# A change to a kernel

A Trainium2 kernel in Tile. Each change is traced through the code before it is run; then its result is given, and at the end why.

## The inputs

From the reference program:

~~~python
D_MODEL = 1024
BATCH = 1
SEQ = 256
DEPTH = 2
N_RET_HEADS = 4
RET_QK_DIM = D_MODEL // N_RET_HEADS
RET_V_DIM = 2 * RET_QK_DIM
RET_QK_TOTAL = N_RET_HEADS * RET_QK_DIM
RET_V_TOTAL = N_RET_HEADS * RET_V_DIM
RET_IN_WIDTH = 2 * RET_QK_TOTAL + 2 * RET_V_TOTAL
RET_CHUNK = 128
ROPE_BASE = 10000.0
POOL_WINDOWS = (2, 4, 8, 16)
POOL_GROUPS = len(POOL_WINDOWS)
POOL_GROUP_WIDTH = D_MODEL // POOL_GROUPS
D_FF = ((8 * D_MODEL // 3 + 255) // 256) * 256
N_EXPERTS = 8
TOP_K = 2
D_FF_EXPERT = 7 * D_MODEL // 2
MOE_BLOCK = 256
N_MOD = 6
EPS = 1e-6
N_A = (DEPTH + 1) // 2
N_B = DEPTH // 2
kernel_name = 'hybrid_retention_pool_moe_adaln'
_drawn_inputs = setup_inputs
def setup_inputs(seed: int = 0) -> dict:
    key = jax.random.key(seed)
    ks = jax.random.split(key, 24)
    f32 = jnp.float32
    nrm = lambda k, shape, s: jax.random.normal(k, shape, f32) * s
    D = D_MODEL
    return {
        'x': nrm(ks[0], (BATCH, SEQ, D), 1.0),
        'c': nrm(ks[1], (BATCH, D), 1.0),
        'ada_w': nrm(ks[2], (DEPTH, D, N_MOD * D), 0.5 * D ** -0.5),
        'ada_b': nrm(ks[3], (DEPTH, N_MOD * D), 0.01),
        'norm_gain': 1.0 + nrm(ks[4], (DEPTH, 2, D), 0.05),
        'ret_w_in': nrm(ks[5], (N_A, D, RET_IN_WIDTH), D ** -0.5),
        'ret_gn_gain': 1.0 + nrm(ks[6], (N_A, RET_V_TOTAL), 0.05),
        'ret_w_out': nrm(ks[7], (N_A, RET_V_TOTAL, D), RET_V_TOTAL ** -0.5),
        'ffn_w_gate': nrm(ks[8], (N_A, D, D_FF), D ** -0.5),
        'ffn_w_up': nrm(ks[9], (N_A, D, D_FF), D ** -0.5),
        'ffn_w_down': nrm(ks[10], (N_A, D_FF, D), D_FF ** -0.5),
        'pool_w': nrm(ks[11], (N_B, POOL_GROUPS, POOL_GROUP_WIDTH, POOL_GROUP_WIDTH), POOL_GROUP_WIDTH ** -0.5),
        'pool_b': nrm(ks[12], (N_B, POOL_GROUPS, POOL_GROUP_WIDTH), 0.01),
        'pool_scale': 1.0 + nrm(ks[13], (N_B, D), 0.1),
        'moe_router': nrm(ks[14], (N_B, D, N_EXPERTS), D ** -0.5),
        'moe_w_gate': nrm(ks[15], (N_B, N_EXPERTS, D, D_FF_EXPERT), D ** -0.5),
        'moe_w_up': nrm(ks[16], (N_B, N_EXPERTS, D, D_FF_EXPERT), D ** -0.5),
        'moe_w_down': nrm(ks[17], (N_B, N_EXPERTS, D_FF_EXPERT, D), D_FF_EXPERT ** -0.5),
        'final_norm_gain': 1.0 + nrm(ks[18], (D,), 0.05),
    }
def setup_inputs(seed=0):
    import zlib
    import numpy as np
    out = dict(_drawn_inputs(seed))
    spreads = {}
    factors = {'ada_b': 3.062, 'ret_gn_gain': 5.315, 'pool_b': 23.048, 'pool_scale': 2.676}
    for name, (base, spread) in spreads.items():
        noise = np.random.default_rng([zlib.crc32(name.encode()), seed]).standard_normal(out[name].shape)
        drawn = base * np.exp(spread * noise) if base else spread * noise
        out[name] = __import__('jax').numpy.asarray(drawn.astype(out[name].dtype))
    for name, factor in factors.items():
        out[name] = (out[name] * factor).astype(out[name].dtype)
    return out
~~~

## The kernel

This version passes the check below. Parts that the changes do not touch are left out, as marked.

~~~python
import math
from collections import deque
from contextlib import ExitStack, contextmanager, nullcontext
import concourse.bass as bass
import concourse.tile as tile
from concourse import mybir
from concourse.bass import ds
from concourse._compat import with_exitstack
F = mybir.dt.float32
R = mybir.dt.float32r
I32 = mybir.dt.int32
AF = mybir.ActivationFunctionType
# ... lines 13 to 15 left out
SP = mybir.EngineType.SP
P = 128
D = 1024
KD = D // P
T = 256
TB = T // P
EPS = 1e-6
NH = 4
DV = 512
DFF = 2816
NFB = DFF // 256
NE = 8
DFE = 3584
NJ = DFE // 512
WINDOWS = (2, 4, 8, 16)
C_GAIN, C_ADAB, C_PB, C_PS, C_FG, C_GN, C_RT = 0, 32, 128, 136, 144, 152, 168
N_COLS = C_RT + 64
K_ID, K_TRI, K_IOTA, K_LOW, K_DM = 0, 128, 256, 384, 448
K_CS = K_DM + NH * 384
K_BAND = K_CS + 2 * TB * P
N_CONST = K_BAND + 4 * 384
W_FIRST = (8, 4, 0, 2)
W_REST = (5, 9, 1, 3, 6, 10, 7, 11)
N_RAW, N_SPL, N_E8, N_OHT = 6, 3, 4, 4
HALF = P // 2
N_WIDE = 3
WIDE = tuple(0 < p <= N_WIDE for p in range(NE))
_wide = iter([(p, j) for p in range(1, N_WIDE + 1) for j in range(NJ)])
# ... lines 44 to 51 stand in the diff
    nc = tc.nc
    cst = ctx.enter_context(tc.tile_pool(name="cst", bufs=1))
    act = ctx.enter_context(tc.tile_pool(name="act", bufs=1))
    sm = ctx.enter_context(tc.tile_pool(name="sm", bufs=3))
    psA = ctx.enter_context(tc.tile_pool(name="psA", bufs=6, space=PSUM))
    psT = ctx.enter_context(tc.tile_pool(name="psT", bufs=2, space=PSUM))
    def bank():
        return psA.tile([P, 512], F, tag="a", name="bank")
    def tbank():
        return psT.tile([P, 512], F, tag="t", name="tbank")
    def buf(tag, shape, bufs=1, dt=F, name=None):
        return act.tile([P] + shape, dt, tag=tag, name=name or tag, bufs=bufs)
    def w2(shape, name, dt=F):
        return buf("w2", shape, 4, dt, name)
    c1 = act.tile([1, D], F, tag="g_row", name="c1", bufs=1)
    nc.sync.dma_start(c1, c_row)
    xs = cst.tile([P, TB, D], F, name="xs")
    for b in range(TB):
        nc.sync.dma_start(xs[:, b], x[b * P:(b + 1) * P, :])
    kp = cst.tile([P, K_DM], F, name="kp")
    ident = kp[:, K_ID:K_ID + P]
    col = cst.tile([P, N_COLS], F, name="col")
    nc.sync.dma_start(ident, const[:, K_ID:K_ID + P])
    ada_first = act.tile([P, 2048], F, tag="raw", name="raw", bufs=N_RAW)
    nc.sync.dma_start(ada_first, ada_0[0])
    nc.sync.dma_start(col, cols)
# ... lines 78 to 81 left out
    nc.vector.tensor_add(fold, ident[:, 0:HALF], ident[:, HALF:P])
    cb = buf("cb", [2048])[:, :D]
    silu_c = nc.scalar.activation(c1, c1, AF.Silu)
    for h in range(2):
        ps = tbank()
        nc.tensor.matmul(ps, one[0:1].to_broadcast([1, P]), c1[:, 512 * h:512 * (h + 1)], start=True, stop=True)
        nc.vector.tensor_copy(cb[:, 512 * h:512 * (h + 1)], ps)
    def split(hi, lo, src):
        return nc.scalar.activation(hi, src, AF.Copy), nc.vector.tensor_sub(lo, src, hi.bitcast(F))
    @contextmanager
    def behind(*instructions):
        with ExitStack() as s:
            for i in instructions:
# ... lines 95 to 100 stand in the diff
            ring.append((tag, bufs, uses - 1))
        t = buf(tag, [2048], bufs, name="raw")
        n = 1024 if in_halves else 2048
        for c in range(0, 2048, n):
            nc.sync.dma_start(t[:, c:c + n], src[:, c:c + n])
        return t
    def weights(src, step=2048, held=((), (), (), ()), in_halves=False):
# ... lines 108 to 115 stand in the diff
                    splits.append(split(hi[:, strip], lo[:, strip], t[:, strip]))
            parts.append((hi, lo))
        def at(c, n=512):
            hi, lo = parts[c // 2048]
            return hi[:, c % 2048:c % 2048 + n], lo[:, c % 2048:c % 2048 + n]
        at.splits = splits
        return at
    def mm3(ps, xh, xl, wh, wl, start, stop):
        nc.tensor.matmul(ps, xh, wh, start=start, stop=False)
        nc.tensor.matmul(ps, xh, wl, start=False, stop=False)
        nc.tensor.matmul(ps, xl, wh, start=False, stop=stop)
    mod = cst.tile([P, 96], F, name="mod")
    def ada_sums(src, ms, w=None):
        if w is None:
            w = load(src)
        for s, m in zip((w[:, :D], w[:, D:]), ms):
            nc.vector.scalar_tensor_tensor(s, s, 1.0, cb, op0=ALU.mult, op1=ALU.mult, accum_out=mod[:, m:m + 1])
    ada_done = 0
    def ada_next(n):
        nonlocal ada_done
        for _ in range(n):
            if ada_done < 40:
# ... lines 138 to 140 left out
                if m % 8 == 6:
                    s = slice(m - 6, m + 2)
                    nc.vector.tensor_add(mod[:, s], mod[:, s], col[:, C_ADAB + m - 6:C_ADAB + m + 2])
    def mcol(l, m):
        return mod[:, 48 * l + 8 * m:48 * l + 8 * m + 8]
    def row_to(ps, cols4):
        for i in range(4):
            nc.tensor.transpose(ps[:, i * P:(i + 1) * P], cols4[:, i:i + 1].to_broadcast([P, P]), ident)
    def row(r, cols8, bank_of=None):
        for h in range(0, KD, 4):
            ps = (bank_of or tbank)()
            row_to(ps, cols8[:, h:h + 4])
            nc.scalar.activation(r[:, h * P:(h + 4) * P], ps, AF.Copy)
        return r
    def gain_of(l, i):
        c = C_GAIN + (2 * l + i) * KD
        return col[:, c:c + KD]
    def acol(l, s, gain):
        a = cst.tile([P, KD], F, name=f"acol{l}{s}")
        nc.vector.scalar_tensor_tensor(a, mcol(l, s + 1), 1.0, gain, op0=ALU.add, op1=ALU.mult)
        return a
    def rstd_of(ss, scale, n=1):
        v = sm.tile([P, n], F, tag="var", name="var")
        nc.vector.tensor_scalar(v, ss, scale, EPS, op0=ALU.mult, op1=ALU.add)
        s = sm.tile([P, n], F, tag="sd", name="sd")
        root = nc.scalar.activation(s, v, AF.Sqrt)
# ... lines 167 to 169 left out
    def norm_scale(b, junk):
        ss = sm.tile([P, 2], F, tag="ss", name="ss")
        v = sm.tile([P, 1], F, tag="var", name="var")
        for n in range(2):
            c = slice(512 * n, 512 * (n + 1))
            nc.scalar.activation(junk(n), xs[:, b, c], AF.Square, scale=D ** -0.5, accum_out=ss[:, n:n + 1])
            if n == 0:
                nc.vector.tensor_scalar(v, ss[:, 0:1], EPS, None, op0=ALU.add)
        s = sm.tile([P, 1], F, tag="sd", name="sd")
        root = nc.scalar.activation(s, ss[:, 1:2], AF.Sqrt, bias=v)
# ... lines 180 to 182 left out
    def table(func, after):
        t = sm.tile([P, 1], F, tag="tab", name="tab")
        nc.scalar.activation(t, after, func, scale=0.0)
    def normed(xn, b):
        rs, root = norm_scale(b, lambda n: xn[:, b, 512 * n:512 * (n + 1)])
        return root, nc.vector.tensor_scalar_mul(xn[:, b], xs[:, b], rs), rs
    def hT_parts():
        return buf("T_h", [KD, T], dt=R), buf("T_l", [KD, T], dt=R)
    def mod_f(vector, out, ps, a, s, k):
        if vector:
            nc.vector.tensor_scalar(out, ps, a[:, k:k + 1], s[:, k:k + 1], op0=ALU.mult, op1=ALU.add)
        else:
            nc.scalar.activation(out, ps, AF.Identity, scale=a[:, k:k + 1], bias=s[:, k:k + 1])
    def mod_T(hi, lo, ps, a, s, k, vector=False):
        t = w2([ps.shape[1]], "hT_f")
        mod_f(vector, t, ps, a, s, k)
        return split(hi, lo, t)
    def transpose4(src):
        ps = tbank()
        for i in range(4):
            nc.tensor.transpose(ps[:, i * P:(i + 1) * P], src[:, i * P:(i + 1) * P], ident)
        return ps
    def tok(b):
        return slice(b * P, (b + 1) * P)
    with behind(silu_c):
        table(AF.Sqrt, one)
    xn = buf("a8", [TB, D], 2, name="xn")
# ... lines 210 to 213 left out
    xT = buf("e8", [KD, T], N_E8, name="xT")
    for b in range(TB):
        for g in range(0, KD, 4):
            ps = transpose4(xn[:, b, g * P:(g + 4) * P])
            nc.scalar.activation(xT[:, g:g + 4, tok(b)], ps.rearrange("p (c t) -> p c t", c=4), AF.Copy)
    scale1 = cst.tile([P, KD], F, name="scale1")
    nc.vector.tensor_scalar(scale1, col[:, C_ADAB + 8:C_ADAB + 16], 1.0, None, op0=ALU.add)
    first = [[tbank() for _ in range(TB)]] + [[bank() for _ in range(TB)] for _ in range(3)]
    for k in range(KD):
        ada_sums(ada_0[k], (k, 8 + k), None if k else ada_first)
        nc.scalar.activation(mod[:, k:k + 1], mod[:, k:k + 1], AF.Identity, bias=col[:, C_ADAB + k:C_ADAB + k + 1])
        nc.vector.scalar_tensor_tensor(a1[:, k:k + 1], mod[:, 8 + k:9 + k], scale1[:, k:k + 1], gain_of(0, 0)[:, k:k + 1],
                                       op0=ALU.add, op1=ALU.mult)
        h_k = mod_T(hh[:, k], hl[:, k], xT[:, k], a1, mod, k)
        at = weights(w_0[k], 1024, held=((), h_k))
        for f in range(4):
            wh, wl = at(512 * f)
            for b in range(TB):
                mm3(first[f][b], hh[:, k, tok(b)], hl[:, k, tok(b)], wh, wl, k == 0, k == KD - 1)
    kd = buf("kd", [K_BAND - K_DM])
    nc.sync.dma_start(kd, const[:, K_DM:K_BAND])
    nc.sync.dma_start(kp[:, P:K_DM], const[:, P:K_DM])
    def rotary(pss):
        for b in range(TB):
            c0 = K_CS - K_DM + 2 * P * b
            cs = kd[:, c0:c0 + 2 * P].rearrange("p (s o d) -> p s o d", s=2, o=1)
            psv = pss[b].rearrange("p (a d) -> p a d", d=P)
            pc = w2([2, 2, P], "rot_c")
            qs = w2([2, 2, P], "rot_s")
            for d, i in ((pc, 0), (qs, 1)):
                nc.vector.tensor_mul(d.rearrange("p h s d -> p (h s) d"), psv, cs[:, i].to_broadcast([P, 4, P]))
            o = w2([2, 2, P], "rot_o")
# ... lines 246 to 248 left out
            yield b, ps.rearrange("p (c t) -> p c t", c=4)
    def win_done(f, pss, st):
        if f < 4:
            if f < 2:
                st["qk"] = buf("qk", [2, 4, T])
            d = st["qk"][:, f // 2]
            for b, ps in rotary(pss):
                nc.scalar.activation(d[:, :, tok(b)], ps, AF.Copy)
        else:
            h = f % 4
            if f"vy{h}" not in st:
                st[f"vy{h}"] = buf("a8", [2, TB, DV], 2)
            for b in range(TB):
                if f < 8:
                    nc.scalar.activation(st[f"vy{h}"][:, 0, b], pss[b], AF.Copy)
                else:
                    nc.scalar.activation(st[f"vy{h}"][:, 1, b], pss[b], AF.Silu)
    def scores(h, st):
        ps = tbank()
        i0 = 2 * (h % 2)
        q, k = st["qk"][:, 0], st["qk"][:, 1]
        for i in (i0, i0 + 1):
            nc.tensor.matmul(ps[:, 0:256], k[:, i, 0:P], q[:, i, :], start=(i == i0), stop=(i > i0))
        for i in (i0, i0 + 1):
            nc.tensor.matmul(ps[:, 256:384], k[:, i, P:T], q[:, i, P:T], start=(i == i0), stop=(i > i0))
        s = st[f"s{h}"] = buf("dT", [384], 2, name="sT")
        nc.vector.tensor_mul(s, ps[:, 0:384], kd[:, 384 * h:384 * (h + 1)])
    def attend(h, st):
# ... lines 277 to 290 left out
        rs, _ = rstd_of(mv[:, :, 1], 1.0, TB)
        for b in range(TB):
            nc.scalar.activation(y[:, b], y[:, b], AF.Copy, scale=rs[:, b:b + 1])
            ps = transpose4(y[:, b])
            for i in range(4):
                gain = col[:, C_GN + 4 * h + i:C_GN + 4 * h + i + 1]
                p1, hi = ps[:, i * P:(i + 1) * P], yT[:, 0, i, tok(b)]
# ... lines 298 to 305 left out
    st = {}
# ... lines 307 to 310 left out
    after = {0: [(attend, 0)], 2: [(attend, 1)], 4: [(scores, 2), (scores, 3)], 6: [(attend, 2)], 7: [(attend, 3)]}
    for i, f in enumerate(W_REST):
        at = weights(w_in[i])
# ... lines 314 to 324 left out
    for h in range(NH):
        yT = st[f"yT{h}"]
        at = weights(w_out[h])
        last = h == NH - 1
        steps = [(i, b) for i in range(4) for b in range(TB)]
        if last:
            steps = [(i, b) for b in range(TB) for i in range(4)]
# ... lines 332 to 342 left out
    for b in range(TB):
        root, scaled, _ = normed(xn, b)
# ... lines 345 to 349 left out
        else:
            with behind(root):
                table(AF.Silu, xs[:, b, 0:1])
        for g in range(0, KD, 4):
            ps = transpose4(xn[:, b, g * P:(g + 4) * P])
            for i in range(4):
                k = g + i
                h_done = mod_T(hh[:, k, tok(b)], hl[:, k, tok(b)], ps[:, i * P:(i + 1) * P], a, mcol(0, 3), k, i % 2)
    acc = [[bank() for _ in range(2)] for _ in range(TB)]
    def ffn_T(hd):
        ps = tbank().rearrange("p (c t) -> p c t", c=2)
        for b in range(TB):
            for c in range(2):
                nc.tensor.transpose(ps[:, c, tok(b)], hd[:, b, c * P:(c + 1) * P], ident)
        th = buf("dT", [2, 2, T], 2, R, name="dT")
        split(th[:, 0], th[:, 1], ps)
        return th
    def gu_block(j, hd_before):
        at = weights(f_gu[j], **{} if j else dict(step=1024, held=(early, early, late, late)))
        hd = w2([TB, 256], "ffn_h")
        pss = [bank() for _ in range(TB)]
        th = None
        steps = [(b, k) for b in range(TB) for k in range(KD)] if j == 0 else [(b, k) for k in range(KD) for b in range(TB)]
        for i, (b, k) in enumerate(steps):
            if i == 8 and j:
                th = ffn_T(hd_before)
            wh, wl = at(512 * k)
            mm3(pss[b], hh[:, k, tok(b)], hl[:, k, tok(b)], wh, wl, k == 0, k == KD - 1)
        for b in range(TB):
            sg = w2([256], "sg")
            nc.scalar.activation(sg, pss[b][:, 0:256], AF.Silu)
            nc.vector.tensor_mul(hd[:, b], pss[b][:, 256:512], sg)
        return hd, th
    def down_weights(j):
        return weights(f_dn[:, 2048 * j:2048 * (j + 1)])
    def down_block(j, at, th, c, b):
        for n in range(2):
            wh, wl = at(1024 * c + 512 * n)
            mm3(acc[b][n], th[:, 0, c, tok(b)], th[:, 1, c, tok(b)], wh, wl, j == 0 and c == 0, j == NFB - 1 and c == 1)
    hd = None
    for j in range(NFB):
        hd, th = gu_block(j, hd)
        if 0 < j < NFB - 1:
            at = down_weights(j - 1)
            for c in range(2):
                for b in range(TB):
                    down_block(j - 1, at, th, c, b)
        with behind(*h_done):
            ada_next(ADA_F[j])
        if j == 7:
            g_row = row(buf("g_row", [D]), mcol(0, 5))
            gs = cst.tile([P, KD], F, name="gs")
            nc.vector.tensor_mul(gs, mcol(1, 2), col[:, C_PS:C_PS + KD])
            gsb = cst.tile([P, KD], F, name="gsb")
            nc.vector.tensor_mul(gsb, gs, col[:, C_PB:C_PB + KD])
            r = buf("qk", [2, D], name="pool_rows")
            gs_row, gsb_row = row(r[:, 0], gs), row(r[:, 1], gsb)
            a_p, s_p = acol(1, 0, gain_of(1, 0)), mcol(1, 0)
        if j == 9:
            assert ada_done == 40
            a_m, s_m = acol(1, 3, gain_of(1, 1)), mcol(1, 3)
            rt0 = col[:, C_RT:C_RT + NE * KD].rearrange("p (k e) -> p k e", e=NE)
            rt = cst.tile([P, KD, NE], F, name="rt")
            nc.vector.tensor_mul(rt, rt0, a_m.rearrange("p (k o) -> p k o", o=1).to_broadcast([P, KD, NE]))
            ps = tbank()
# ... lines 415 to 419 left out
    table(AF.Sqrt, hd[:, 1, 0:1])
    last = [(NFB - 2, down_weights(NFB - 2), th)]
    kb = buf("cb", [2048], name="kb")[:, :N_CONST - K_BAND]
    nc.sync.dma_start(kb, const[:, K_BAND:N_CONST])
    wp = load(pool_w)
# ... lines 425 to 428 left out
    last.append((NFB - 1, down_weights(NFB - 1), ffn_T(hd)))
    for b in range(TB):
        for j, at, th in last:
            for c in range(2):
                down_block(j, at, th, c, b)
    xn = buf("T_l", [TB, D], name="xn_p")
    hT = buf("a8", [TB, KD, P], 2, name="hT_p")
    hw = buf("kd", [TB, D], name="hw")
    for b in range(TB):
# ... lines 438 to 440 left out
        nc.vector.tensor_add(xs[:, b], xs[:, b], gsb_row)
    ring.append(ring.popleft())
    r = buf("raw", [2, D], N_RAW, name="m_rows")
    am_row, sm_row = row(r[:, 0], a_m, bank), row(r[:, 1], s_m, bank)
    xm = buf("T_h", [TB, D], name="xm")
    xT = []
    def turn_xs(b):
        xT.append(buf("dT", [KD, P], 2, name="xT_r"))
        for g in range(0, KD, 4):
            ps = transpose4(xs[:, b, g * P:(g + 4) * P])
# ... lines 451 to 453 left out
            else:
                nc.scalar.activation(d, ps.rearrange("p (c t) -> p c t", c=4), AF.Copy)
    def band(ps, n, rows, src, start, stop):
        for i in range(2):
            g = 2 * n + i
            nc.tensor.matmul(ps[:, 256 * i:256 * (i + 1)], kb[:, 384 * g:384 * (g + 1)][:, rows],
                             src[:, 256 * g:256 * (g + 1)], start=(start and i == 0), stop=(stop and i == 1))
    for b in range(TB):
        pooled = [bank() for _ in range(2)]
# ... lines 463 to 466 left out
        if b:
            for n in range(2):
                band(pooled[n], n, slice(2 * P, 3 * P), hw[:, 0], True, False)
            turn_xs(0)
        for n in range(2):
            ps = bank()
# ... lines 473 to 477 left out
            nc.scalar.activation(hw[:, b, 512 * n:512 * (n + 1)], ps, AF.Copy)
        for n in range(2):
            band(pooled[n], n, slice(b * P, (b + 1) * P), hw[:, b], b == 0, True)
            c = slice(512 * n, 512 * (n + 1))
            nc.vector.tensor_add(xs[:, b, c], xs[:, b, c], pooled[n])
            nc.vector.tensor_mul(xm[:, b, c], xs[:, b, c], am_row[:, c])
    lg = cst.tile([P, TB, NE], F, name="lg")
    turn_xs(1)
    for b in range(TB):
        rs, root = norm_scale(b, lambda n: w2([512], "junk"))
        ps = tbank()
        for k in range(KD):
            nc.tensor.matmul(ps[:, 0:NE], xT[b][:, k], rt[:, k], start=(k == 0), stop=(k == KD - 1))
        nc.vector.scalar_tensor_tensor(lg[:, b], ps[:, 0:NE], rs, lg0, op0=ALU.mult, op1=ALU.add)
        if b == 0:
            for c in (slice(0, 512), slice(512, 1024)):
                nc.vector.scalar_tensor_tensor(xm[:, b, c], xm[:, b, c], rs, sm_row[:, c], op0=ALU.mult, op1=ALU.add)
# ... lines 495 to 498 left out
    above = buf("oh", [TB, NE, 2, NE], name="above")
    gt, eq = above[:, :, :, 0], above[:, :, :, 1]
    low = kp[:, K_LOW:K_LOW + 64].rearrange("p (o e j) -> p o e j", o=1, e=NE).to_broadcast([P, TB, NE, NE])
    nc.vector.tensor_tensor(eq, lg_j, lg_e, op=ALU.is_equal)
    nc.vector.tensor_tensor(gt, lg_j, lg_e, op=ALU.is_gt)
    nc.vector.tensor_mul(eq, eq, low)
    sel = small([TB, NE], "sel")
    nc.vector.tensor_reduce(sel, above.rearrange("p b e i j -> p b e (i j)"), axis=AX.X, op=ALU.add)
# ... lines 507 to 538 stand in the diff
    nc.tensor.matmul(ps[:, 8:16], tri, sel[:, 1], start=True, stop=False)
    nc.tensor.matmul(ps[:, 8:16], ones, sel[:, 0], start=False, stop=True)
    slot = small([TB, NE], "slot")
    nc.vector.tensor_copy(slot, ps[:, 0:16].rearrange("p (b e) -> p b e", b=TB))
    iota = kp[:, K_IOTA:K_IOTA + P]
    def gating():
        mx = small([TB], "mx")
        nc.vector.tensor_reduce(mx, lg, axis=AX.X, op=ALU.max)
        gate = small([TB, NE], "gate")
        bc = lambda a: a.rearrange("p (b o) -> p b o", o=1).to_broadcast([P, TB, NE])
        nc.vector.tensor_sub(gate, lg, bc(mx))
        nc.scalar.activation(gate, gate, AF.Exp)
        nc.vector.tensor_mul(gate, gate, sel)
        den = small([TB], "den")
        nc.vector.tensor_reduce(den, gate, axis=AX.X, op=ALU.add)
# ... lines 554 to 565 stand in the diff
        tmp = buf("oh", [4 * N * N], name="tmp")
        over = tmp[:, 0:2 * N * N].rearrange("p (e i j) -> p e i j", e=N, i=2)
        nc.vector.tensor_tensor(over[:, :, 1], cj, ce, op=ALU.is_equal)
        nc.vector.tensor_tensor(over[:, :, 0], cj, ce, op=ALU.is_gt)
        lower = kp[:, K_LOW:K_LOW + 64].rearrange("p (e j) -> p e j", e=NE)[:, 1:, 1:]
# ... lines 571 to 576 stand in the diff
        part = tmp[:, 3 * N * N:].rearrange("p (r e) -> p r e", r=N)
        def take(a, out):
            nc.vector.tensor_mul(part, at, a.rearrange("p (o e) -> p o e", o=1).to_broadcast([P, N, N]))
            nc.vector.tensor_reduce(out, part, axis=AX.X, op=ALU.add)
        place = small([N], "place")
# ... lines 582 to 593 stand in the diff
        nc.vector.tensor_scalar(room[:, 1:], room[:, 1:], float(HALF), None, op0=ALU.add)
        more = small([NE], "more")
        nc.vector.tensor_sub(more, cnt, room)
        most = small([1], "most")
        nc.vector.tensor_reduce(most, more, axis=AX.X, op=ALU.max)
# ... lines 599 to 605 stand in the diff
            if narrow:
                nc.vector.tensor_scalar(oh[:, b].rearrange("p (o s) -> p o s", o=2),
                                        iota[:, 0:HALF].rearrange("p (o s) -> p o s", o=1).to_broadcast([P, 2, HALF]),
                                        slots[b], sels[b], op0=ALU.is_equal, op1=ALU.mult)
            else:
# ... lines 611 to 640 stand in the diff
    def up(at, xe, narrow=False):
        ps = bank()
        for k in range(KD):
            wh, wl = at(512 * k)
            if narrow:
                mm2(ps, xe[:, k], wh, wl, k == 0, k == KD - 1)
# ... lines 647 to 655 stand in the diff
    def moe_T(hd):
# ... lines 657 to 663 stand in the diff
        return t
    def fold_T(gu):
        ps = tbank().rearrange("p (g c t) -> p g c t", g=2, c=4)
        for i, a in enumerate(gu):
            for c in range(4):
                nc.tensor.matmul(ps[:, i, c], a[:, c * P:(c + 1) * P], fold, start=True, stop=True)
        sg = w2([4, HALF], "sg_n")
# ... lines 671 to 679 stand in the diff
                wh, wl = at(1024 * c + 512 * n)
                if narrow:
# ... lines 682 to 705 stand in the diff
    ready = {0: prepare(xe_of(0), pick(slot, 0), pick(sel, 0), True)}
# ... lines 707 to 782 stand in the diff
            rs, _ = norm_scale(b, lambda n: o[:, 512 * n:512 * (n + 1)])
            for c in (slice(0, 512), slice(512, 1024)):
                nc.vector.scalar_tensor_tensor(o[:, c], xs[:, b, c], rs, f_row[:, c], op0=ALU.mult, op1=ALU.mult)
                nc.sync.dma_start(out[b * P:(b + 1) * P, c], o[:, c])
    finish()
    most = nc.values_load(most_i[0:1, 0:1], min_val=0, max_val=T,
                          skip_runtime_bounds_check_because="a count of 256 tokens at most")
    with tc.If(most > 0):
        slot2 = cst.tile([P, TB, NE], F, name="slot2")
        nc.vector.tensor_sub(slot2, slot, room.rearrange("p (o e) -> p o e", o=1).to_broadcast([P, TB, NE]))
        with tc.For_i(0, NE, 1) as e:
            se = sm.tile([P, TB, 1], F, tag="slot_e", name="slot_e")
            nc.vector.tensor_copy(se, slot2[:, :, ds(e, 1)])
            ge = sm.tile([P, TB, 1], F, tag="gate_e", name="gate_e")
            nc.vector.tensor_copy(ge, gate[:, :, ds(e, 1)])
            sl = sm.tile([P, TB, 1], F, tag="sel_e", name="sel_e")
            nc.vector.tensor_copy(sl, sel[:, :, ds(e, 1)])
            xe, ohT, steps = prepare(buf("a8", [2, KD, P], 2, R, name="xe"), [se[:, b] for b in range(TB)],
                                     [sl[:, b] for b in range(TB)])
            for step in steps:
                step()
# ... lines 804 to 812 stand in the diff
    import numpy as np
    f32 = np.float32
    k = np.zeros((P, N_CONST), f32)
    k[:, K_ID:K_ID + P] = np.eye(P)
    k[:, K_TRI:K_TRI + P] = np.triu(np.ones((P, P)), 1)
    k[:, K_IOTA:K_IOTA + P] = np.arange(P)
    k[:, K_LOW:K_LOW + 64] = np.tril(np.ones((NE, NE)), -1).reshape(1, 64)
    t = np.arange(T)
    for g, w in enumerate(WINDOWS):
        m = ((t[None, :] >= t[:, None]) & (t[None, :] - t[:, None] < w)) / np.minimum(t + 1, w)[None, :].astype(np.float64)
        m = m - np.eye(T)
# ... lines 824 to 834 left out
    half = 128
    inv = f32(10000.0) ** (-np.arange(half, dtype=f32) / f32(half))
# ... lines 837 to 842 left out
def _layout(i):
    import numpy as np
    A = {n: np.asarray(a) for n, a in i.items()}
    def cols(a):
        return np.ascontiguousarray(a.reshape(-1, P).T)
# ... lines 848 to 850 left out
    r = {"x": A["x"].reshape(T, D)}
# ... lines 852 to 854 left out
    r["c_row"] = A["c"].reshape(1, D)
    r["const"] = _constants()
    w = A["ada_w"].transpose(0, 2, 1).reshape(96, P, D)
    r["ada_0"] = w[:16].reshape(2, KD, P, D).transpose(1, 2, 0, 3).reshape(KD, P, 2048)
    r["ada"] = w[16:].reshape(40, 2, P, D).transpose(0, 2, 1, 3).reshape(40, P, 2048)
# ... lines 860 to 862 left out
    r["w_out"] = A["ret_w_out"][0].reshape(4, 4, P, D).transpose(0, 2, 1, 3).reshape(4, P, 4096)
    r["f_gu"] = np.concatenate([tiles(A[n][0], 256) for n in ("ffn_w_gate", "ffn_w_up")], 3).reshape(NFB, P, 4096)
    r["f_dn"] = A["ffn_w_down"][0].reshape(22, P, D).transpose(1, 0, 2).reshape(P, 22 * D)
    r["pool_w"] = A["pool_w"][0].reshape(4, 2, P, 256).transpose(2, 0, 1, 3).reshape(P, 2048)
    for n, s in (("m_g", "moe_w_gate"), ("m_u", "moe_w_up")):
        r[n] = A[s][0].reshape(NE, KD, P, NJ, 512).transpose(0, 3, 2, 1, 4).reshape(NE * NJ * P, 4096)
    r["m_d"] = A["moe_w_down"][0].reshape(NE, NJ, 4, P, D).transpose(0, 1, 3, 2, 4).reshape(NE * NJ * P, 4096)
    return {n: np.ascontiguousarray(a) for n, a in r.items()}
def kernel(**inputs):
# ... lines 872 to 875 left out
    for name, a in _layout(inputs).items():
        arrays[f"in_{name}_dram"] = a
        args.append(nc.dram_tensor(f"in_{name}_dram", a.shape, mybir.dt.from_np(a.dtype), kind="ExternalInput").ap())
    args.append(nc.dram_tensor("out_0_dram", (T, D), F, kind="ExternalOutput").ap())
# ... lines 880 to 882 left out
    return r.results[0]["out_0_dram"].reshape(1, T, D)
~~~

## The check

Each version is built for the chip and then run in the instruction-level simulator with its race detector on. The run must end, and the outputs must be finite and agree with the reference within bounds. A version can fail by a data race, a semaphore race, a deadlock, NaN or inf, wrong values, a read of memory that it has not written, or a refusal by the build. The simulator fills memory that was never written with NaN and refuses most reads of bytes that still belong to an earlier tile. Tile gives a tile its slot at its first write; tiles of one tag take their slots in the order in which the code first writes them, while other ready work may be reordered; a deadlock over slots is found when the kernel is built.

## Change 1, to the kernel above

~~~diff
--- before.py
+++ after.py
@@ -44,8 +44,11 @@
 _narrow = iter([(p, j) for p in range(N_WIDE + 1, NE) for j in range(NJ)])
 BLOCKS = [(0, j) for j in range(NJ)] + [next(_wide if t % 7 in (0, 2, 4) else _narrow) for t in range(7 * NJ)]
 assert len(set(BLOCKS)) == NE * NJ and BLOCKS[-1] == (NE - 1, NJ - 1)
+PROGRAM = [("d", BLOCKS[i - 2]) if what == "d" else (what, BLOCKS[i]) for i in range(NE * NJ + 2) for what in "gud"
+           if (i > 1 if what == "d" else i < NE * NJ)]
+AHEAD = 4
 ALWAYS = math.inf
-SPARE = ((8, "a8", 2, 2), (11, "kd", 1, 3), (12, "qk", 1, 10), (12, "cb", 1, ALWAYS), (9, "T_l", 1, ALWAYS))
+SPARE = ((8, "a8", 2, 2), (11, "kd", 1, 3))
 ADA_B, ADA_O, ADA_F = (1, 1, 1, 1, 1, 1, 1, 1), (3, 3, 0, 0), (0, 0, 4, 4, 3, 3, 3, 3, 3, 3, 0)
 @with_exitstack
 def trunk(ctx, tc, x, cols, c_row, const, ada_0, ada, w_0, w_in, w_out, f_gu, f_dn, pool_w, m_g, m_u, m_d, out):
@@ -95,6 +98,11 @@
                 s.enter_context(tc.issue_after(i.ins))
             yield
     ring = deque([("raw", N_RAW, ALWAYS)] * N_RAW)
+    halves = deque([("w_hi", "w_lo", N_SPL)] * N_SPL)
+    def halves_of():
+        tag_hi, tag_lo, bufs = halves[0]
+        halves.rotate(-1)
+        return buf(tag_hi, [2048], bufs, R, name="w_hi"), buf(tag_lo, [2048], bufs, R, name="w_lo")
     def load(src, in_halves=False):
         tag, bufs, uses = ring.popleft()
         if uses > 1:
@@ -108,8 +116,7 @@
         parts, splits = [], []
         for h in range(0, src.shape[1], 2048):
             t = load(src[:, h:h + 2048], in_halves)
-            hi = buf("w_hi", [2048], N_SPL, R)
-            lo = buf("w_lo", [2048], N_SPL, R)
+            hi, lo = halves_of()
             for c in range(0, 2048, step):
                 strip = slice(c, c + step)
                 with behind(*held[len(splits)]):
@@ -507,32 +514,36 @@
     chosen = nc.vector.tensor_scalar(sel, sel, 2.0, None, op0=ALU.is_lt)
     for c in (slice(0, 512), slice(512, 1024)):
         nc.vector.scalar_tensor_tensor(xm[:, 1, c], xm[:, 1, c], rs, sm_row[:, c], op0=ALU.mult, op1=ALU.add)
-    n_blocks = NE * NJ
     expert = [0] + [None] * (NE - 1)
     def sources():
-        def rows(a, i):
-            p, j = BLOCKS[i]
-            if p == 0:
-                return a[j * P:(j + 1) * P, :]
-            if expert[p] is None:
-                expert[p] = nc.values_load(place_i[0:1, p - 1:p], engines=[SP], min_val=1, max_val=NE - 1,
+        for what, (p, j) in PROGRAM:
+            a = dict(g=m_g, u=m_u, d=m_d)[what]
+            if p and expert[p] is None:
+                expert[p] = nc.values_load(known[0][0:1, p - 1:p], engines=[SP], min_val=1, max_val=NE - 1,
                                            skip_runtime_bounds_check_because="a permutation of 1 to 7")
-            return a[ds((expert[p] * NJ + j) * P, P), :]
-        for i in range(n_blocks + 2):
-            if i < n_blocks:
-                yield rows(m_g, i)
-                yield rows(m_u, i)
-            if i > 1:
-                yield rows(m_d, i - 2)
-    srcs = sources()
+            rows = a[ds((expert[p] * NJ + j) * P, P), :] if p else a[j * P:(j + 1) * P, :]
+            for h in range(2):
+                yield rows[:, 2048 * h:2048 * (h + 1)]
+    halves.append(("cb", "T_l", 1))
     once = [ring[i][:2] + (1,) for i in range(2)]
     ring.rotate(-2)
     for place, *spare in SPARE:
         ring.insert(place, tuple(spare))
     ring.extendleft(reversed(once))
-    ps = tbank()
-    for _ in range(2):
-        nc.tensor.matmul(ps, ident, xs[:, 1, 0:512], start=True, stop=True)
+    feed, stream = sources(), deque()
+    def fetch(step=2048):
+        src = next(feed, None)
+        if src is not None:
+            t, (hi, lo) = load(src), halves_of()
+            for c in range(0, 2048, step):
+                split(hi[:, c:c + step], lo[:, c:c + step], t[:, c:c + step])
+            stream.append((hi, lo))
+    def next_weights():
+        pair = [stream.popleft() for _ in range(2)]
+        def at(c, n=512):
+            hi, lo = pair[c // 2048]
+            return hi[:, c % 2048:c % 2048 + n], lo[:, c % 2048:c % 2048 + n]
+        return at
     ps = tbank()
     tri = kp[:, K_TRI:K_TRI + P]
     nc.tensor.matmul(ps[:, 0:8], tri, sel[:, 0], start=True, stop=True)
@@ -554,12 +565,13 @@
         nc.vector.reciprocal(den, den)
         nc.vector.tensor_mul(gate, gate, bc(den))
         return gate, row(buf("g_row", [D], name="g2_row"), mcol(1, 5))
-    def ordering():
+    def ordering(known):
         N = NE - 1
         ps = tbank()
         for b in range(TB):
             nc.tensor.matmul(ps[:, 0:NE], ones, sel[:, b], start=(b == 0), stop=(b == TB - 1))
         cnt = small([NE], "cnt")
+        yield
         nc.vector.tensor_copy(cnt, ps[:, 0:NE])
         cj = cnt[:, 1:].rearrange("p (o j) -> p o j", o=1).to_broadcast([P, N, N])
         ce = cnt[:, 1:].rearrange("p (e o) -> p e o", o=1).to_broadcast([P, N, N])
@@ -571,6 +583,7 @@
         nc.vector.tensor_mul(over[:, :, 1], over[:, :, 1], lower)
         rank = small([N], "rank")
         nc.vector.tensor_reduce(rank, over.rearrange("p e i j -> p e (i j)"), axis=AX.X, op=ALU.add)
+        yield
         at = tmp[:, 2 * N * N:3 * N * N].rearrange("p (r e) -> p r e", r=N)
         nc.vector.tensor_tensor(at, rank.rearrange("p (o e) -> p o e", o=1).to_broadcast([P, N, N]),
                                 iota[:, 0:N].rearrange("p (r o) -> p r o", o=1).to_broadcast([P, N, N]), op=ALU.is_equal)
@@ -582,12 +595,14 @@
         take(iota[:, 1:NE], place)
         place_i = cst.tile([P, N], I32, name="place_i")
         nc.vector.tensor_copy(place_i, place)
+        yield
         placed = []
         for name, a in (("slot", slot), ("sel", sel), ("gate", gate)):
             t = small([TB, N], name + "_p")
             for b in range(TB):
                 take(a[:, b, 1:], t[:, b])
             placed.append(t)
+            yield
         room = small([NE], "room")
         nc.vector.memset(room[:, 0:1], float(HALF))
         nc.vector.tensor_scalar(room[:, 1:], rank, float(N_WIDE), float(HALF), op0=ALU.is_lt, op1=ALU.mult)
@@ -599,7 +614,7 @@
         nc.vector.tensor_scalar(most, most, 0.0, None, op0=ALU.max)
         most_i = cst.tile([P, 1], I32, name="most_i")
         nc.vector.tensor_copy(most_i, most)
-        return place_i, placed, room, most_i
+        known.extend([place_i, placed, room, most_i])
     def one_hot(slots, sels, narrow):
         oh = buf("oh", [TB, P])
         for b in range(TB):
@@ -611,30 +626,35 @@
                 nc.vector.tensor_scalar(oh[:, b], iota, slots[b], sels[b], op0=ALU.is_equal, op1=ALU.mult)
         return oh
     def prepare(xe, slots, sels, narrow=False):
-        oh = None
         ohT = buf("ohT", [T], N_OHT, R)
         ns = HALF if narrow else P
+        st = {}
+        def hot():
+            st["oh"] = one_hot(slots, sels, narrow)
         def gather(n):
-            nonlocal oh
-            if n == 0:
-                oh = one_hot(slots, sels, narrow)
-            ps = tbank()[:, 0:4 * ns]
+            oh = st["oh"]
+            ps = st[n] = tbank()[:, 0:4 * ns]
             for i in range(4):
                 c = slice(P * (4 * n + i), P * (4 * n + i + 1))
                 for b in range(TB):
                     nc.tensor.matmul(ps[:, i * ns:(i + 1) * ns], xm[:, b, c], oh[:, b, 0:ns], start=(b == 0), stop=(b == TB - 1))
-            ps = ps.rearrange("p (c t) -> p c t", c=4)
+            return True
+        def parts(n):
+            ps = st.pop(n).rearrange("p (c t) -> p c t", c=4)
             k = slice(4 * n, 4 * (n + 1))
             if narrow:
                 split(xe[:, k, 0], xe[:, k, 1], ps)
             else:
                 split(xe[:, 0, k], xe[:, 1, k], ps)
         def back():
-            ps = tbank()
+            oh = st.pop("oh")
+            ps = st["back"] = tbank()
             for b in range(TB):
                 nc.tensor.transpose(ps[:, tok(b)], oh[:, b], ident)
-            nc.scalar.activation(ohT, ps[:, 0:T], AF.Copy)
-        return xe, ohT, [lambda n=n: gather(n) for n in range(2)] + [back]
+            return True
+        def back_out():
+            nc.scalar.activation(ohT, st.pop("back")[:, 0:T], AF.Copy)
+        return xe, ohT, [hot, lambda: gather(0), lambda: parts(0), lambda: gather(1), lambda: parts(1) or back(), back_out]
     def mm2(ps, x, wh, wl, start, stop):
         nc.tensor.matmul(ps, x, wh, start=start, stop=False)
         nc.tensor.matmul(ps, x, wl, start=False, stop=stop)
@@ -647,9 +667,11 @@
             else:
                 mm3(ps, xe[:, 0, k], xe[:, 1, k], wh, wl, k == 0, k == KD - 1)
         return ps
-    def hidden(pg, pu):
+    def silu(pg):
         sg = w2([512], "sg")
         nc.scalar.activation(sg, pg, AF.Silu)
+        return sg
+    def hidden(sg, pu):
         hd = w2([512], "moe_h")
         nc.vector.tensor_mul(hd, pu, sg)
         return hd
@@ -657,7 +679,7 @@
         ps = transpose4(hd)
         th = buf("dT", [2, 4, P], 2, R, name="dT")
         split(th[:, 0], th[:, 1], ps.rearrange("p (c t) -> p c t", c=4))
-        return th
+        yield th
     def take_out(ps, name):
         t = w2([512], name)
         nc.scalar.activation(t, ps, AF.Copy)
@@ -671,9 +693,10 @@
         nc.scalar.activation(sg, ps[:, 0], AF.Silu)
         hd = w2([4, HALF], "h_n")
         nc.vector.tensor_mul(hd, ps[:, 1], sg)
+        yield None
         th = buf("dT", [4, 2, HALF], 2, R, name="dT")
         split(th[:, :, 0], th[:, :, 1], hd)
-        return th
+        yield th
     def down(at, th, ye, first, last, narrow=False):
         for c in range(4):
             for n in range(2):
@@ -682,24 +705,41 @@
                     mm2(ye[n], th[:, c], wh, wl, first and c == 0, last and c == 3)
                 else:
                     mm3(ye[n], th[:, 0, c], th[:, 1, c], wh, wl, first and c == 0, last and c == 3)
-    def combine(ye, ohT, gates, g2_row, last=False):
-        yp = buf("kd", [1 if last else 2, D], dt=F if last else R, name="yp")
-        def take(n):
-            c = slice(512 * n, 512 * (n + 1))
-            t = yp[:, 0, c] if last else w2([512], "y_g")
-            nc.vector.tensor_mul(t, ye[n], g2_row[:, c])
-            if not last:
-                split(yp[:, 0, c], yp[:, 1, c], t)
+    def combine(ye, ohT, gates, g2_row, y_g, last=False):
+        st = {}
+        half = lambda n: slice(512 * n, 512 * (n + 1))
+        def scaled():
+            to = y_g
+            if last:
+                st["yp"] = buf("kd", [1, D], name="yp")
+                to = st["yp"][:, 0]
+            for n in range(2):
+                nc.vector.tensor_mul(to[:, half(n)], ye[n], g2_row[:, half(n)])
+        def upper():
+            st["yp"] = buf("kd", [2, D], dt=R, name="yp")
+            for n in range(2):
+                nc.scalar.activation(st["yp"][:, 0, half(n)], y_g[:, half(n)], AF.Copy)
+        def lower():
+            yp = st["yp"]
+            for n in range(2):
+                nc.vector.tensor_sub(yp[:, 1, half(n)], y_g[:, half(n)], yp[:, 0, half(n)].bitcast(F))
         def give(n, b):
-            c = slice(512 * n, 512 * (n + 1))
-            ps = tbank()
+            ps, yp = tbank(), st["yp"]
+            st["ps"] = ps
             if last:
-                nc.tensor.matmul(ps, ohT[:, tok(b)].bitcast(F), yp[:, 0, c], start=True, stop=True)
+                nc.tensor.matmul(ps, ohT[:, tok(b)].bitcast(F), yp[:, 0, half(n)], start=True, stop=True)
             else:
-                nc.tensor.matmul(ps, ohT[:, tok(b)], yp[:, 0, c], start=True, stop=False)
-                nc.tensor.matmul(ps, ohT[:, tok(b)], yp[:, 1, c], start=False, stop=True)
-            nc.vector.scalar_tensor_tensor(xs[:, b, c], ps, gates[b], xs[:, b, c], op0=ALU.mult, op1=ALU.add)
-        return [lambda: (take(0), take(1))] + [lambda n=n, b=b: give(n, b) for n in range(2) for b in range(TB)]
+                for i in range(2):
+                    nc.tensor.matmul(ps, ohT[:, tok(b)], yp[:, i, half(n)], start=(i == 0), stop=(i == 1))
+            return True
+        def add(n, b):
+            c = half(n)
+            nc.vector.scalar_tensor_tensor(xs[:, b, c], st.pop("ps"), gates[b], xs[:, b, c], op0=ALU.mult, op1=ALU.add)
+        steps = [scaled] if last else [scaled, upper, lower]
+        for n in range(2):
+            for b in range(TB):
+                steps += [lambda n=n, b=b: give(n, b), lambda n=n, b=b: add(n, b)]
+        return steps
     pick = lambda a, e: [a[:, b, e:e + 1] for b in range(TB)]
     xe_n = buf("a8", [2, KD, 2, HALF], 2, R, name="xe_n")
     xe_of = lambda p: buf("a8", [2, KD, P], 2, R, name="xe") if WIDE[p] else xe_n[:, (p > 0) * (p + 1) % 2]
@@ -707,76 +747,87 @@
     for run in ready[0][2]:
         run()
     with behind(root, chosen):
-        coming = weights(next(srcs), 1024)
-    def behind_next():
-        return behind(*coming.splits[len(coming.splits) // 2]) if coming else nullcontext()
-    def advance():
-        nonlocal coming
-        at, src = coming, next(srcs, None)
-        coming = None if src is None else weights(src)
-        return at
+        for _ in range(2):
+            fetch(1024)
     steps, first_steps = [], []
+    held = None
     def step():
-        if first_steps or steps:
-            (first_steps or steps).pop(0)()
-    def turned_of(i, parts):
-        return moe_T(parts) if WIDE[BLOCKS[i][0]] else fold_T(parts)
+        nonlocal held
+        queue = held or first_steps or steps
+        if queue:
+            held = queue if queue.pop(0)() else None
     def picked(a, placed, p):
         return pick(a, 0) if p == 0 else pick(placed, p - 1)
-    outs, ths = {}, {}
-    def down_of(i):
-        p, j = BLOCKS[i]
-        if j == 0:
-            outs[p] = [bank(), bank()]
-        down(advance(), ths.pop(i), outs[p], j == 0, j == NJ - 1, not WIDE[p])
-        if j == NJ - 1 and p < NE - 1:
-            while steps:
-                steps.pop(0)()
-            steps.extend(combine(outs[p], ready[p][1], picked(gate, gate_p, p), g2_row))
-            steps.pop(0)()
+    y_gs = buf("qk", [2, D], name="y_g")
+    gates, mid, ths, outs, known = {}, {}, {}, {}, []
+    turning = None
+    def finish_combine(p):
+        steps.extend(combine(outs[p], ready[p][1], picked(gate, known[1][2], p), g2_row, y_gs[:, len(outs) % 2], p == NE - 1))
     def prepare_next(p):
+        slot_p, sel_p, _ = known[1]
         ready[p] = prepare(xe_of(p), pick(slot_p, p - 1), pick(sel_p, p - 1), not WIDE[p])
         first_steps.extend(ready[p][2])
-    mid = None
-    for i, (p, j) in enumerate(BLOCKS):
-        wide = WIDE[p]
-        pg = up(advance(), ready[p][0], not wide)
-        with behind_next():
-            if not wide:
-                g_out = take_out(pg, "g_out")
-            if i:
-                ths[i - 1] = turned_of(i - 1, mid)
+    def turn(block=None):
+        nonlocal turning
+        if block is not None:
+            turning = block, (moe_T if WIDE[block[0]] else fold_T)(mid.pop(block))
+        if turning is not None:
+            th = next(turning[1])
+            if th is not None:
+                ths[turning[0]] = th
+                turning = None
+    with tc.manual_schedule():
+        while len(stream) < AHEAD:
+            fetch()
+        for n, (what, block) in enumerate(PROGRAM):
+            p, j = block
+            wide = WIDE[p]
+            if what == "d":
+                if j == 0:
+                    outs[p] = [bank(), bank()]
+                if block == BLOCKS[-1]:
+                    turn(block)
+                    while block not in ths:
+                        turn()
+                down(next_weights(), ths.pop(block), outs[p], j == 0, j == NJ - 1, not wide)
+                fetch()
+                if j == NJ - 1:
+                    while p == NE - 1 and (first_steps or steps):
+                        step()
+                    finish_combine(p)
+                    if p < NE - 1:
+                        steps.pop(-11)()
+            else:
+                if what == "g":
+                    while held or first_steps and first_steps[0] in ready[p][2]:
+                        step()
+                ps = up(next_weights(), ready[p][0], not wide)
+                fetch()
+                i = BLOCKS.index(block)
+                if what == "g":
+                    gates[block] = silu(ps) if wide else take_out(ps, "g_out")
+                    if i:
+                        turn(BLOCKS[i - 1])
+                else:
+                    sg = gates.pop(block)
+                    mid[block] = hidden(sg, ps) if wide else (sg, take_out(ps, "u_out"))
+                    turn()
+                    if block == (0, 0):
+                        gate, g2_row = gating()
+                        steps.extend([lambda it=ordering(known): next(it, None)] * 8)
+                    if p == 0 and j == 4:
+                        prepare_next(1)
+                    if p == 0 and j == 5:
+                        prepare_next(N_WIDE + 1)
+                    if wide and j == NJ - 1 and p < N_WIDE or not wide and j == 4 and N_WIDE < p < NE - 1:
+                        prepare_next(p + 1)
             step()
-        pu = up(advance(), ready[p][0], not wide)
-        with behind_next():
-            mid = hidden(pg, pu) if wide else (g_out, take_out(pu, "u_out"))
-            if p == 0 and j == 4:
-                prepare_next(1)
-            if p == 0 and j == 5:
-                prepare_next(N_WIDE + 1)
-            if wide and j == NJ - 1 and p < N_WIDE or not wide and j == 4 and N_WIDE < p < NE - 1:
-                prepare_next(p + 1)
+            fetch()
+        f_row = row(y_gs[:, 1], col[:, C_FG:C_FG + KD])
+        table(AF.Sqrt, xs[:, 0, 0:1])
+        while steps:
             step()
-        if i > 1:
-            down_of(i - 2)
-            step()
-        if i == 1:
-            with behind_next():
-                gate, g2_row = gating()
-                place_i, (slot_p, sel_p, gate_p), room, most_i = ordering()
-        if i == n_blocks - 8:
-            f_row = row(buf("qk", [D], name="f_row"), col[:, C_FG:C_FG + KD])
-    ths[n_blocks - 1] = turned_of(n_blocks - 1, mid)
-    down_of(n_blocks - 2)
-    while steps:
-        step()
-    last = coming
-    down_of(n_blocks - 1)
-    steps += combine(outs[NE - 1], ready[NE - 1][1], picked(gate, gate_p, NE - 1), g2_row, True)
-    with behind(last.splits[-1][0]):
-        table(AF.Sqrt, xs[:, 0, 0:1])
-    while steps:
-        step()
+    place_i, _, room, most_i = known
     def finish():
         for b in range(TB):
             o = buf("a8", [D], 2, name="o")
@@ -804,9 +855,9 @@
             ye = [bank(), bank()]
             for j in range(NJ):
                 at = ds((e * NJ + j) * P, P)
-                hd = hidden(up(weights(m_g[at, :]), xe), up(weights(m_u[at, :]), xe))
-                down(weights(m_d[at, :]), moe_T(hd), ye, j == 0, j == NJ - 1)
-            for step in combine(ye, ohT, [ge[:, b] for b in range(TB)], g2_row):
+                hd = hidden(silu(up(weights(m_g[at, :]), xe)), up(weights(m_u[at, :]), xe))
+                down(weights(m_d[at, :]), next(moe_T(hd)), ye, j == 0, j == NJ - 1)
+            for step in combine(ye, ohT, [ge[:, b] for b in range(TB)], g2_row, y_gs[:, 0]):
                 step()
         finish()
 def _constants():
~~~

### Trace

1. Hunks in order.
 - PROGRAM, AHEAD = 4; SPARE loses qk, cb and T_l.
 - `halves`, `halves_of` pick the tags of the split weights.
 - `weights` uses `halves_of()`.
 - `sources` yields 2048-column halves; (cb, T_l) joins `halves`; warm-up matmuls go; `fetch`, `next_weights` arrive.
 - `ordering` becomes a generator that fills `known` (tag oh, one tbank).
 - `prepare` becomes six steps (oh, tbank, a8, ohT).
 - `silu`/`hidden` are separated; `moe_T`, `fold_T` become generators (w2, dT).
 - `combine` becomes 11 or 9 steps (kd, qk as `y_g`, tbank).
 - The main loop runs PROGRAM under `tc.manual_schedule()`; `f_row` goes to `y_gs[:, 1]`.
 - The fallback loop follows the new signatures.

2. PROGRAM. i = 0: g0, u0. i = 1: g1, u1. i = 2: g2, u2, d0. i = 55: g55, u55, d53. i = 56: d54. i = 57: d55. That makes 168 items and 336 halves. `sources` walks the same list, so each pair taken by `next_weights` is the two halves of its own matrix, columns 0:2048 and 2048:4096. `at(c)` indexes by c // 2048, as `weights` does.

3. Weight slots. Three w_hi/w_lo pairs plus cb/T_l give four sets. Two fetches, then `while len(stream) < AHEAD`, fill all four. Can a fifth set be written too early? Each item pops two, traces its matmuls, then fetches twice, so the overwritten set is one whose readers are already in the program. The last items get None from `next(feed, None)`, and the stream empties at d55. The first write of cb is the fourth fetch; the earlier cb tile `kb` is read by `band`, traced before. T_l's `xn_p` likewise belongs to the pooling code above. Both old tiles hold 2048 floats, so the shape fits.

4. Raw slots. Is a spare still used once its tag is wanted? kd has three uses. With six raw entries and the two once-entries ahead, kd loads fall near 9, 17 and 25; if omitted lines lengthened the ring they move to about 13, 25 and 36. `upper` for p = 0 follows d6, the 25th item, when some 53 halves have been fetched. All kd loads precede it. a8's two loads fall near 8 and 16, or about 10 and 22 on the longer ring; the first wide xe is written at g5, item 14, around half 30. It closes.

5. `known`. Is it read before it is filled? `ordering` has six yields, so the seventh `next` runs `known.extend`. The list `[lambda ...] * 8` repeats one object with one generator. Steps run at u0, g1, u1, g2, u2, d0, g3: filled at g3. The first p > 0 half is fetched about two items before g7, and `prepare_next(1)` runs at u4. Both are later. `gating()` is called before the generator runs, so `gate` exists for `take`. The count bank stays live from the first step to the second, with at most one other tbank used between them, out of two.

6. Expert order. Wide 1 occupies t = 0,2,4,7,9,11,14; 2 ends at 30; 3 ends at 46. Narrow 4 ends at t = 12, 5 at 24, 6 at 36, 7 at 48. Downs keep this order, two blocks later.

7. Does `y_gs[:, len(outs) % 2]` collide? At the finishes of 0, 4, 1, 5, 2, 6, 3 the lengths are 1, 3, 4, 5, 6, 7, 8: halves 1, 1, 0, 1, 0, 1, 0. Experts 0 and 4 share a half but are 13 blocks apart, about 39 step calls; `upper` and `lower` of expert 0 are long past. Experts 4 and 1 are two blocks apart and use different halves. `steps.pop(-11)` takes the first of the eleven just appended, `scaled`, so the accumulating banks are read at once. For the last expert the queue is flushed first, and all nine steps run in the tail.

8. PSUM. Two outs pairs at most are open (4 and 1, 5 and 2, and so on), four banks, plus one pg or pu evacuated immediately: five of six. In tbank, a pending `gather` or `give` returns True and pins `held`, so the next step on that queue is its reader; `turn` needs one more. Two suffice. The accumulation flags in `give` are start for i = 0 and stop for i = 1, as required.

9. Prepared inputs. Before each g the loop `while held or first_steps and first_steps[0] in ready[p][2]` drains p's steps only if they head the list. Could another expert stand ahead? Prepare(1) begins at u4 and prepare(4) at u5. Counting calls: u4, d2, two at g5, u5, d3 complete expert 1; g6, u6, d4, g7, u7, d5 complete expert 4 before g8. Later prepares start at t = 8 (5), 14 (2), 20 (6), 30 (3), 33 (7), so they never overlap. Expert 2 is needed at t = 16 and is drained there. xe_n halves: 0 to half 0, 4 to 1, 5 to 0, 6 to 1, 7 to 0; each earlier occupant has finished its ups. Expert 5 writes half 0 while 4 reads half 1. The wide xe is rewritten after u(p, 6).

10. Small tags. dT: th(i-1) is written at g_i or u_i; th(i-3) was consumed at the end of i-1, so two are live. At i = 57 th55 follows d54. w2 has four: g_out(i-1), u_out(i-1), g_out(i), sg_n, then h_n, which takes a slot released by the fold matmuls traced just before. ohT has four: the sixth tile (expert 6, t = 20 on) needs expert 4's release, whose ten remaining steps end about t = 19. oh: `tmp` ends at d0 and the next `hot` is at u4. kd's yp is reused only after the previous queue entries, since steps are FIFO. No count breaks.

11. Tail. `f_row` uses half 1 of `y_gs` after expert 6's combine was flushed, and the final `scaled` writes kd. The fallback loop writes `y_gs[:, 0]` only, so the second `finish()` still reads an intact `f_row`. `place_i, _, room, most_i = known` matches four entries. `next(moe_T(hd))` receives th at its first yield.

12. Operands: `upper` rounds on ScalarE into R, and `lower` subtracts its F view on VectorE, the same split as before. `scaled` reads one PSUM input and one SBUF row; the Trainium skill ("PSUM — Partial Sum Buffer") allows one PSUM tensor input per VectorE instruction. No GpSimd operand is added. kd holds 2048 floats, as yp does, so no tag grows.

13. Weighing. No step found a live tile overwritten or a queue that waits on later work. Inside the manual schedule every reader precedes the slot's next writer in program order, so no cycle is visible. The riskiest access is the reused `y_gs` half, closed by the alternation in step 7 and the FIFO queue. The remaining doubt is the behaviour of `tc.manual_schedule()` and the omitted ring lines. The forecast is a pass.

Verdict before the run: it passes the check (chance of passing: 84 in 100).

### Result

The version passed the check. It also gave the right result on a Trainium2 chip.

## Why change 1 passed

A near version deadlocked:

~~~text
DeadlockException: Deadlock detected!
Tile raw_10280 (needed by I-10229, BassTileLoopBlock from kernel.py::844) is waiting for a slot of tag 'raw' (without tag= or offset=, a tile's tag is its name) of pool 'act' (bufs=6); only 1 of that tag's slots is held (by f_row_10163), but this control-flow block can't start until as many are free as its body uses.
If the tiles on a line above must be live at the same time, raise bufs= for their tag or give some of them another tag.
  line 931, in kernel: with tile.TileContext(nc) as tc:
~~~

From that version to this one:

~~~diff
--- before.py
+++ after.py
@@ -824,5 +824,5 @@
             step()
             fetch()
-        f_row = row(buf("raw", [2048], N_RAW, name="f_row")[:, :D], col[:, C_FG:C_FG + KD])
+        f_row = row(y_gs[:, 1], col[:, C_FG:C_FG + KD])
         table(AF.Sqrt, xs[:, 0, 0:1])
         while steps:
~~~

The easiest place to break is the home of `f_row`. It is written near the end of the main program, but `finish` reads it twice: once before the `If`, and again after the fallback `For_i`. Its slot therefore stays held across the whole loop block.

The near version put it in `buf("raw", [2048], N_RAW, name="f_row")`. The body loads two 2048-column halves for each of `m_g`, `m_u` and `m_d`, in each of seven `j`, so it cycles through the `raw` tag. The message states the deciding rule: a control-flow block can't start until as many slots are free as its body uses. It names `f_row_10163` as the holder of one of `bufs=6`. That the body wants all six is likely, from its 42 loads and the message. The holder's last reader stands after the loop, so the slot can never come free.

Here `row(y_gs[:, 1], ...)` writes into the `qk` tile that already exists. The body makes no new `qk` tile and writes only `y_gs[:, 0]`, so `f_row` keeps its bytes and takes no `raw` slot. Half 1 was last used by expert 6's combine. Its steps stand in the FIFO queue ahead of expert 3's, and `while p == NE - 1 and (first_steps or steps)` empties that queue before the last expert's steps are queued.

The trace in hindsight. The forecast was right. Step 11 decided it in part: it shows `f_row` intact for the second `finish()`. It asks only about bytes, though, never which slots the loop block must find free, and that is where the near version failed. Step 13's "no cycle is visible" speaks only of the manual schedule.

Step 7 is false in "all nine steps run in the tail": the `step()` that ends the d55 item runs the first, `scaled`, before `f_row`, leaving eight for the tail. The order stays sound. Step 9 is also off where it says that expert 2 "is drained there" at t = 16: its six steps run from the u of t = 14 to the d item of t = 15, so none is left to drain.

Step 4 guessed at the ring's length from left-out lines. The pass settles its doubt, and step 13's about `tc.manual_schedule()`, for this build. The fallback loop's own run is not shown.

To carry over. When a change gives a new tag to a tile that is written before a loop block, read after it and not used in its body, check that the body does not need every slot of that tag, as well as that nothing overwrites the tile's bytes.
